# A change to a kernel

A Trainium2 kernel in raw Bass. Each change is traced through the code before it is run; then its result is given, and at the end why.

## The inputs

From the reference program:

~~~python
D_MODEL = 1024
BATCH = 1
SEQ = 512
DEPTH = 1
DEC_BATCH = 8
DEC_SEQ = 4
PAST_LEN = 1024
PAGE_SIZE = 128
D_CONV = D_MODEL // 2
CONV_W = 31
N_HEADS = 16
HEAD_DIM = D_MODEL // N_HEADS
N_KV_HEADS = 4
KV_GROUP = N_HEADS // N_KV_HEADS
IDX_HEADS = 8
IDX_DIM = 64
TOPK_MAX = 256
Q_BLOCK = 128
ROPE_THETA = 500000.0
ROPE_FRAC = 4
PEER_HEADS = 8
PEER_NKEYS = 128
PEER_N_EXPERTS = PEER_NKEYS * PEER_NKEYS
PEER_DQ = 128
PEER_TOPK = 16
PEER_BLOCK = 128
ALPHA = (2.0 * DEPTH) ** 0.25
BETA = (8.0 * DEPTH) ** -0.25
LN_EPS = 1e-5
kernel_name = 'gated_conformer_dsa_peer_decoder_step'
_gather_rows = jax.vmap(lambda a, i: jnp.take(a, i, axis=0))
_drawn_inputs = setup_inputs
def setup_inputs(seed: int = 0) -> dict:
    key = jax.random.key(seed)
    ks = jax.random.split(key, 24)
    n_pages = PAST_LEN // PAGE_SIZE
    n_used = DEC_BATCH * n_pages
    n_pool = n_used + max(1, n_used // 4)
    nrm = lambda k, shape: jax.random.normal(k, shape, dtype=jnp.float32)
    sizes, _ = _proj_layout()
    col_scale = jnp.concatenate([jnp.full((s,), sc, dtype=jnp.float32) for s, sc in
                                 zip(sizes, (1.0, 1.0, 1.0, BETA, 1.0, 1.0, 1.0, 1.0, 1.0))])
    page_table = jax.random.permutation(ks[0], n_pool)[:n_used].reshape(DEC_BATCH, n_pages).astype(jnp.int32)
    return {
        'x_prompt': nrm(ks[1], (BATCH, SEQ, D_MODEL)),
        'x_sample': nrm(ks[2], (DEC_BATCH, DEC_SEQ, D_MODEL)),
        'cache_k': nrm(ks[3], (n_pool, PAGE_SIZE, N_KV_HEADS, HEAD_DIM)),
        'cache_v': nrm(ks[4], (n_pool, PAGE_SIZE, N_KV_HEADS, HEAD_DIM)) * BETA,
        'cache_kidx': nrm(ks[5], (n_pool, PAGE_SIZE, IDX_DIM)),
        'state_conv': nrm(ks[6], (DEC_BATCH, CONV_W - 1, D_CONV)) * 0.5,
        'page_table': page_table,
        'w_in': nrm(ks[7], (D_MODEL, sum(sizes))) * D_MODEL ** -0.5 * col_scale,
        'conv_w': nrm(ks[8], (CONV_W, D_CONV)) * CONV_W ** -0.5,
        'conv_b': nrm(ks[9], (D_CONV,)) * 0.01,
        'conv_ln_g': 1.0 + 0.05 * nrm(ks[10], (D_CONV,)),
        'conv_ln_b': 0.01 * nrm(ks[11], (D_CONV,)),
        'w_conv_out': nrm(ks[12], (D_CONV, D_MODEL)) * D_CONV ** -0.5 * BETA,
        'w_out': nrm(ks[13], (D_MODEL, D_MODEL)) * D_MODEL ** -0.5 * BETA,
        'ln1_g': 1.0 + 0.05 * nrm(ks[14], (D_MODEL,)),
        'ln1_b': 0.01 * nrm(ks[15], (D_MODEL,)),
        'peer_w_query': nrm(ks[16], (D_MODEL, PEER_HEADS, PEER_DQ)) * D_MODEL ** -0.5,
        'peer_keys1': nrm(ks[17], (PEER_HEADS, PEER_NKEYS, PEER_DQ // 2)) * (PEER_DQ // 2) ** -0.5,
        'peer_keys2': nrm(ks[18], (PEER_HEADS, PEER_NKEYS, PEER_DQ // 2)) * (PEER_DQ // 2) ** -0.5,
        'peer_u': nrm(ks[19], (PEER_N_EXPERTS, D_MODEL)) * D_MODEL ** -0.5,
        'peer_v': nrm(ks[20], (PEER_N_EXPERTS, D_MODEL)) * BETA,
        'ln2_g': 1.0 + 0.05 * nrm(ks[21], (D_MODEL,)),
        'ln2_b': 0.01 * nrm(ks[22], (D_MODEL,)),
    }
def setup_inputs(seed=0):
    import zlib
    import numpy as np
    out = dict(_drawn_inputs(seed))
    spreads = {}
    factors = {'conv_b': 4.539, 'conv_ln_b': 6.29, 'ln2_b': 5.67}
    for name, (base, spread) in spreads.items():
        noise = np.random.default_rng([zlib.crc32(name.encode()), seed]).standard_normal(out[name].shape)
        drawn = base * np.exp(spread * noise) if base else spread * noise
        out[name] = __import__('jax').numpy.asarray(drawn.astype(out[name].dtype))
    for name, factor in factors.items():
        out[name] = (out[name] * factor).astype(out[name].dtype)
    return out
~~~

## The kernel

This version passes the check below. Parts that the changes do not touch are left out, as marked.

~~~python
from contextlib import ExitStack
import itertools
import numpy as np
import concourse.bass as bass
from concourse import mybir
F32 = mybir.dt.float32
U32 = mybir.dt.uint32
I32 = mybir.dt.int32
ALU = mybir.AluOpType
ACT = mybir.ActivationFunctionType
AX = mybir.AxisListType
P = 128
D_MODEL = 1024
SEQ = 512
N_TILES = SEQ // P
DEC_BATCH, DEC_SEQ = 8, 4
N_SAMPLE = DEC_BATCH * DEC_SEQ
N_TOKENS = SEQ + N_SAMPLE
PAST_LEN, PAGE = 1024, 128
N_PAGES = PAST_LEN // PAGE
N_POOL = 80
D_CONV, CONV_W = 512, 31
N_HEADS, HEAD_DIM, N_KV = 16, 64, 4
KV_GROUP = N_HEADS // N_KV
D_KV = N_KV * HEAD_DIM
IDX_HEADS, IDX_DIM = 8, 64
# ... lines 27 to 30 left out
PEER_HEADS, PEER_NKEYS, PEER_DQ, PEER_TOPK = 8, 128, 128, 16
SLOTS = PEER_HEADS * PEER_TOPK
ALPHA = 2.0 ** 0.25
LN_EPS = 1e-5
ATT_SCALE = HEAD_DIM ** -0.5
IDX_SCALE = (IDX_HEADS * IDX_DIM) ** -0.5
KC = D_MODEL // P
CC = D_CONV // P
# ... lines 39 to 41 left out
Z_A, Z_B = 0, D_CONV
Z_Q = Z_B + D_CONV
Z_K = Z_Q + N_HEADS * HEAD_DIM
Z_QI = Z_K + D_KV
Z_KI = Z_QI + IDX_HEADS * IDX_DIM
Z_V = Z_KI + IDX_DIM
Z_WI = Z_V + D_KV
Z_GC = Z_WI + IDX_HEADS
Z_GA = Z_GC + D_MODEL
Z_COLS = Z_GA + D_MODEL
N_ROT = (Z_V - Z_Q) // HEAD_DIM
HEAD_AT = [(2 * (i // 8) + i % 2) * KV_GROUP + i // 2 % KV_GROUP for i in range(N_HEADS)]
BLK = 512
N_BLK = Z_COLS // BLK
BLK_REST = Z_COLS - N_BLK * BLK
PLACES, W_PLACES, END_PLACES = 11, 6, 8
QUAD, N_QUADS, LONE = 32, 4, 2
CONV_PARAMS = CONV_W + 3
QB = 2 * DEC_SEQ
HALF = P // 2
DEC_PAIRS = DEC_BATCH // 2
S_HEADS = PEER_HEADS // 4
# ... lines 64 to 66 left out
def _build(nc, io, ctx):
# ... lines 68 to 76 left out
        def link(self, ins):
            self.until(self.mark(ins))
    def sb(name, cols, parts=P, dt=F32):
        return ctx.enter_context(nc.sbuf_tensor(name, [parts, cols], dt))
# ... lines 81 to 84 left out
    ident = sb("ident_s", P)
    conv_p = sb("conv_p", CC * CONV_PARAMS)
    rope = sb("rope_s", 2 * ROPE_DIM)
    zt = sb("zt", Z_COLS)
# ... lines 89 to 100 left out
    soft = soft_score[:, 0:2048]
# ... lines 102 to 104 left out
    conv_acc = sb("conv_acc", D_CONV)
    causal = conv_acc
    U_COLS = CC * (P + CONV_W - 1)
# ... lines 108 to 111 left out
    h_of = [late[:, 0:1024], uah[:, U_COLS + D_MODEL:]]
# ... lines 113 to 118 left out
    g_of = [late[:, 2304:2432], late[:, 2432:2560]]
    rings = sb("rings", PLACES * D_MODEL)
    rope_tmp = soft[:, 0:2 * N_ROT * ROPE_DIM]
    bank = [ctx.enter_context(nc.psum_tensor(f"bank{i}", [P, BLK], F32)) for i in range(4)]
    acc = ctx.enter_context(nc.psum_tensor("acc", [P, D_MODEL], F32))
    wide = ctx.enter_context(nc.psum_tensor("wide", [P, D_MODEL], F32))
# ... lines 125 to 131 stand in the diff
    xT_1 = rings[:, 4 * D_MODEL:5 * D_MODEL].rearrange("p (c n) -> p c n", c=KC)
    xT_2 = rings[:, 5 * D_MODEL:6 * D_MODEL].rearrange("p (c n) -> p c n", c=KC)
# ... lines 134 to 142 left out
    wco = w_conv_out[:, :].rearrange("p (c n) -> p c n", c=CC)
    wou = w_out[:, :].rearrange("p (c n) -> p c n", c=KC)
    wqu = w_query[:, :].rearrange("p (c n) -> p c n", c=KC)
    pk = peer_keys[:, :].rearrange("p (h n) -> p h n", h=PEER_HEADS)
# ... lines 147 to 153 left out
    ln_gb = soft[:, :].rearrange("p (b n) -> p b n", b=2)
    uT3 = uT[:, :].rearrange("p (c n) -> p c n", c=CC)
    ca3 = conv_acc[:, :].rearrange("p (c n) -> p c n", c=CC)
    cy3 = ca3
# ... lines 158 to 160 left out
    aT3 = actT[:, :].rearrange("p (c n) -> p c n", c=KC)
# ... lines 162 to 164 left out
    sk_s = zt[:, 0:512].rearrange("p (h s n) -> p h s n", h=S_HEADS, s=2)
    sk = zt[:, 0:2048].rearrange("p (h s n) -> p h s n", h=PEER_HEADS, s=2)
    cand = zt[:, 2048:4096].rearrange("p (h n) -> p h n", h=PEER_HEADS)
    onehot = queries[:, 0:2 * PEER_TOPK * PEER_TOPK]
    qhT = queries[:, 512:1536].rearrange("p (h n) -> p h n", h=PEER_HEADS)
# ... lines 170 to 181 left out
    quarter = small[:, 784:816]
# ... lines 183 to 187 left out
    stats = small[:, 64:76]
    mean_var = small[:, 76:78]
    rstd = small[:, 78:79]
# ... lines 191 to 195 left out
    logits = small[:, 256:384]
    z_bank = [acc[:, 0:BLK], acc[:, BLK:], wide[:, 0:BLK], wide[:, BLK:]]
    q_rows = zt[:, Z_GC:Z_GC + D_MODEL]
    key_bank = [*t_bank, *s_bank]
    def sem(name):
        return ctx.enter_context(nc.semaphore(name))
    xT_in = sem("xT_in")
    xT_b_in = sem("xT_b_in")
    z_rest_in = sem("z_rest_in")
# ... lines 205 to 217 left out
    rows_out = sem("rows_out")
# ... lines 219 to 239 left out
    conv_mm = sem("conv_mm")
    gates_ready = sem("gates_ready")
    merged = sem("merged")
    m_trans = sem("m_trans")
    m_copied = sem("m_copied")
    out_mm = sem("out_mm")
    x_in = sem("x_in")
    h_ready = sem("h_ready")
    ln2_in = sem("ln2_in")
    h_trans = sem("h_trans")
    h_copied = sem("h_copied")
    pq_mm = sem("pq_mm")
    pq_copied = sem("pq_copied")
    q_trans = sem("q_trans")
    q_copied = sem("q_copied")
    key_mm = sem("key_mm")
    key_copied = sem("key_copied")
    logits_ready = sem("logits_ready")
    exp_ready = sem("exp_ready")
    var_ready = sem("var_ready")
    std_ready = sem("std_ready")
# ... lines 261 to 268 left out
    h_added = sem("h_added")
# ... lines 270 to 284 left out
    scratch = sem("scratch")
    scratch_in = sem("scratch_in")
# ... lines 287 to 291 left out
    w_query_back = sem("w_query_back")
# ... lines 293 to 300 left out
    s_qbd = sem("s_qbd")
# ... lines 302 to 308 left out
    s_rows = sem("s_rows")
    sel_in = sem("sel_in")
# ... lines 311 to 316 stand in the diff
    smp_k = [[u[:, r * KV_COLS:(r + 1) * KV_COLS] for r in range(2)] for u in key_units]
# ... lines 318 to 326 left out
    smp_e = vrows[0:N_SAMPLE, :].rearrange("p (b n) -> p b n", b=DEC_BATCH)
# ... lines 328 to 331 left out
    smp_sel = conv_acc[:, P + 64:2 * P].rearrange("p (r n) -> p r n", r=2)
    smp_taps = soft_score[:, 2560:2560 + 2 * DEC_BATCH * CONV_W].rearrange("p (c b k) -> p c b k", c=2, b=DEC_BATCH)
    smp_qbd = soft_score[:, 2184:2440].rearrange("p (r j n) -> p r j n", r=2, j=2)
# ... lines 335 to 341 stand in the diff
    smp_uTf = queries[:, 0:CC * DEC_BATCH * 34]
    smp_uT = smp_uTf.rearrange("p (c b n) -> p c b n", c=CC, b=DEC_BATCH)
# ... lines 344 to 354 stand in the diff
    LAST = N_TILES - 1
    Q_SLOTS = SLOTS // 4
# ... lines 357 to 360 left out
    def fetches():
# ... lines 362 to 368 stand in the diff
            for k in range(SLOW_U):
                order += [("u", t, k), ("v", t - 1, done + 2 * k), ("v", t - 1, done + 2 * k + 1)]
# ... lines 371 to 386 left out
        for at, (table, tile, number) in FETCHES:
# ... lines 388 to 399 left out
    CLOCK_T = ((0.0, 0.0), (0.012, 10.0), (0.02, 12.0), (0.05, 22.0), (0.09, 36.0), (0.2, 75.0), (0.48, 160.0),
# ... lines 401 to 407 stand in the diff
        start = step_at(t - 1) + FRONT_LAG if t >= 2 else 0.0
# ... lines 409 to 438 left out
    Z_EARLY = 7 * BLK
    def loads_of(t):
        return 48 * t + 32
    def rows_stored(t):
        return 48 * t + 48 + (16 if t == LAST else 0) if t < S_T else 48 * N_TILES + 16 + 80
    AT_IDX, AT_TOPK, AT_ATT, AT_TAIL, AT_PEER = 0.05, 0.09, 0.20, 0.48, 0.71
    AT_S_SUM, AT_S_TOPK, AT_S_ATT, AT_S_TAIL, AT_S_END = 0.04, 0.21, 0.48, 0.84, 1.18
    S_ROUNDS, S_PER_ROUND = 2, 4
    S_IDX_STEP = (AT_S_TOPK - AT_S_SUM) / S_ROUNDS
    S_ATT_STEP = (AT_S_TAIL - AT_S_ATT) / (DEC_PAIRS + 0.2)
# ... lines 449 to 457 left out
        last, landed, age, order = [None] * PLACES, [0] * PLACES, [0] * PLACES, None
# ... lines 459 to 473 left out
    def place_of(t):
        return 1 if t == S_T else t % 2
    def conv_at(x, n):
        return x if n == P else AT_S_TOPK + 0.04 + (x - AT_TAIL) * 2.5
    def tap_at(k):
        return AT_ATT + 0.004 + 0.126 * k / CONV_W
    def taps_before(t):
# ... lines 481 to 486 stand in the diff
            self.at = next(pieces, None)
# ... lines 488 to 491 left out
        while any(x.at is not None for x in strands):
# ... lines 493 to 499 left out
    def _(sp):
# ... lines 501 to 516 left out
        def second_pass():
            for k in range(N_HALVES):
# ... lines 519 to 527 left out
                if k == 1:
                    for j, dst in enumerate((xT_1, xT_2)):
                        sp.dma_start(dst, io["xT_b"][:, :, j * P:(j + 1) * P]).then_inc(xT_b_in, 16)
# ... lines 531 to 537 stand in the diff
            if t == 1:
                sp.wait_ge(projected_b, N_TARGETS * N_HALVES)
            if t >= 2:
                sp.wait_ge(h_added, t - 1)
            sp.dma_start(h_of[t % 2][0:n, :], x_rows).then_inc(x_in, 16)
            sp.dma_start(ln_gb[0:n], io["ln1"].partition_broadcast(n)).then_inc(x_in, 16)
# ... lines 544 to 589 left out
        def page(b, j):
            at = b * N_PAGES + j
            return sp.value_load(page_s[0:1, at:at + 1], min_val=0, max_val=N_POOL - 1)
        def index_pages(r):
            for k in range(S_PER_ROUND):
                pages = [page(S_PER_ROUND * r + k, j) for j in range(N_PAGES)]
                rows = slice(IDX_DIM * (k % 2), IDX_DIM * (k % 2) + IDX_DIM)
# ... lines 597 to 599 left out
        def front_sample():
# ... lines 601 to 618 stand in the diff
                         io["state_conv"][:, DEC_SEQ:, :]).then_inc(rows_out, 16)
            sp.wait_ge(roped, S_T + 1)
            sp.dma_start(io["k_sample"], zt[0:n, Z_K:Z_K + D_KV]).then_inc(rows_out, 16)
# ... lines 622 to 627 left out
            sp.wait_ge(s_idx_mm, S_ROUNDS)
            sp.dma_start(smp_vnew, zs[S_T, 0:n, Z_V:Z_V + D_KV].rearrange("(b q) n -> q b n", q=DEC_SEQ)).then_inc(vnew_in, 16)
            def store_pair(p):
# ... lines 631 to 640 stand in the diff
                    for j in range(N_PAGES):
                        sp.dma_start(smp_k[p % 2][r][:, j * D_KV:(j + 1) * D_KV],
# ... lines 643 to 654 left out
            for p in range(DEC_PAIRS - 1):
# ... lines 656 to 662 left out
                else:
                    for ready, cols in ((s_qk, slice(0, 2 * KV_COLS)), (s_pv, slice(2 * KV_COLS, 4 * KV_COLS))):
                        sp.wait_ge(ready, p + 1)
                        sp.dma_start(w_query[:, cols], io["w_query"][:, cols]).then_inc(w_query_back, 16)
                store_pair(p)
# ... lines 668 to 684 stand in the diff
            sp.dma_start(h_of[1][n * k:n * (k + 1), :], h_s).then_inc(scratch_in, 16)
        sp.wait_ge(h_copied, 2 * S_T + 2)
# ... lines 687 to 695 left out
        for dst in (uT, kT, kiT, vrows):
            nc.gpsimd.memset(dst, 0.0).then_inc(s_zero, 1)
        nc.gpsimd.memset(zero, 0.0).then_inc(s_zero, 1)
        for dst, src in ((ident, "ident"), (conv_p, "conv_params")):
# ... lines 700 to 723 left out
        for ready, dst, src in ((6, w_conv_out, "w_conv_out"), (12, w_out, "w_out"), (18, peer_keys, "peer_keys"),
                                (18, w_query, "w_query")):
# ... lines 726 to 741 left out
    def _(act):
        chain = Chain(act, act_chain)
# ... lines 744 to 764 left out
        def store_blocks():
            for g in range(N_TARGETS * (N_BLK + 1)):
# ... lines 767 to 778 left out
                if sample:
                    for q in range(N_QUADS):
                        act.dma_start(zs[S_T, 0:N_SAMPLE, i * BLK + q * n:i * BLK + (q + 1) * n],
                                      stage[QUAD * q:QUAD * (q + 1), :]).then_inc(z_stored_b[1], 16)
                else:
                    act.dma_start(zs[1 + j, :, i * BLK:i * BLK + width], stage).then_inc(z_stored_b[j % 2], 16)
# ... lines 785 to 796 stand in the diff
        def transposed_indices(u, n):
# ... lines 798 to 801 left out
        def deviation(number, n):
            act.wait_ge(var_ready, number + 1)
            nc.scalar.activation(rstd[0:n, :], mean_var[0:n, 1:2], ACT.Sqrt).then_inc(std_ready, 1)
# ... lines 805 to 822 left out
        def tail(t, n):
            quarters = lambda x: x[:, :].rearrange("p (c n) -> p c n", c=4)[:, :, 0:n]
            for r in range(2):
                yield tail_at(0.552 + 0.003 * r, n)
                act.wait_ge(m_trans, 2 * t + r + 1)
                nc.scalar.copy(aT3[:, 4 * r:4 * r + 4, 0:n], quarters(t_bank[r])).then_inc(m_copied, 1)
            yield tail_at(0.622, n)
            act.wait_ge(out_mm, t + 1)
            deviation(2 * t + 1, n)
            for r in range(2):
                yield tail_at(0.642 + 0.003 * r, n)
                act.wait_ge(h_trans, 2 * t + r + 1)
                nc.scalar.copy(aT3[:, 4 * r:4 * r + 4, 0:n], quarters(t_bank[r])).then_inc(h_copied, 1)
            for r in range(2):
                yield tail_at(0.671 + 0.020 * r, n)
                act.wait_ge(pq_mm, 2 * t + r + 1)
                nc.scalar.copy(q_rows[0:n, r * BLK:(r + 1) * BLK], s_bank[r][0:n, :]).then_inc(pq_copied, 1)
            for r in range(2):
                yield tail_at(0.694 + 0.002 * r, n)
# ... lines 842 to 862 stand in the diff
            step = (hi - lo) / n_groups
            def exp(g):
                act.wait_ge(maxed, before + g + 1)
                for k in range(per):
                    at, cols = g * per + k, slice(k * seen, (k + 1) * seen)
# ... lines 868 to 929 left out
        def front_sample():
# ... lines 931 to 946 left out
            for c in range(CC):
                last = nc.scalar.copy(smp_uT[:, c, :, CONV_W - 1:],
# ... lines 949 to 954 stand in the diff
                if r:
# ... lines 956 to 973 left out
            for p in range(DEC_PAIRS):
# ... lines 975 to 984 left out
                for j, (src, lo, hi) in enumerate(((t_bank[1], 0, 4), (wide[:, 0:BLK], 4, 8))):
# ... lines 986 to 988 left out
                        act.wait_ge(s_pv, p)
# ... lines 990 to 996 stand in the diff
            nc.scalar.activation(gelu_a[:, 0:n], dots[:, 0:n], ACT.Gelu).then_inc(gelued, 1)
# ... lines 998 to 1037 left out
    def _(pe):
# ... lines 1039 to 1100 left out
        def product(dst, n, lhs, rhs, chunks, done, lo, hi):
            for half in range(2):
                for c in range(chunks):
                    yield lo + (hi - lo) * (half * chunks + c) / (2 * chunks)
                    last = nc.tensor.matmul(dst[0:n, half * BLK:(half + 1) * BLK], lhs[:, c, 0:n],
# ... lines 1106 to 1111 stand in the diff
                    last = nc.tensor.transpose(t_bank[r][:, c * P:c * P + n], src[0:n, (4 * r + c) * P:(4 * r + c + 1) * P],
                                               ident[0:n, 0:n])
                last.then_inc(done, 1)
        def conv(t, n):
# ... lines 1116 to 1132 left out
            else:
# ... lines 1134 to 1140 stand in the diff
            halves(zt[:, Z_GC:Z_GC + D_MODEL], n, m_trans)
            yield tail_at(0.558, n)
            pe.wait_ge(m_copied, 2 * t + 2)
# ... lines 1144 to 1150 left out
            pe.wait_ge(h_copied, 2 * t + 2)
# ... lines 1152 to 1159 stand in the diff
                        yield tail_at(0.65 + 0.02 * r + 0.0025 * c, n)
                    last = nc.tensor.matmul(s_bank[r][0:n, :], aT3[:, c, 0:n], wqu[:, c, r * BLK:(r + 1) * BLK],
                                            start=(c == 0), stop=(c == KC - 1))
                last.then_inc(pq_mm, 1)
            yield tail_at(0.692, n)
            pe.wait_ge(pq_copied, 2 * t + 2)
# ... lines 1166 to 1181 stand in the diff
                    last = nc.tensor.matmul(key_bank[j][0:n, i * PEER_NKEYS:(i + 1) * PEER_NKEYS], qhT[rows, hd, 0:n],
                                            pk[rows, hd, :], start=True, stop=True)
                last.then_inc(key_mm, 1)
# ... lines 1185 to 1301 left out
        def front_sample():
# ... lines 1303 to 1332 left out
            for r in range(S_ROUNDS):
# ... lines 1334 to 1348 left out
                for (_, dst, _, width), rectified in zip(spans, smp_relu):
                    last = nc.tensor.matmul(dst[0:n, 0:width], smp_wb[r], rectified,
                                            start=(r == 0 and width == BLK), stop=(r == S_ROUNDS - 1),
                                            skip_group_check=True)
                last.then_inc(s_idx_sum, 1)
# ... lines 1354 to 1360 stand in the diff
                    if i == 2 and p:
                        pe.wait_ge(s_ptc, 3 * p)
                    for j in range(3):
# ... lines 1364 to 1370 stand in the diff
                                lhs, rhs = smp_qbd[:, r, j - 1, :], smp_knew[:, j - 1, b * DEC_SEQ:(b + 1) * DEC_SEQ]
                            last = nc.tensor.matmul(dst[rows, 0:width], lhs, rhs, start=(j == 0), stop=(j == 2),
                                                    skip_group_check=True)
# ... lines 1374 to 1377 left out
            for p in range(DEC_PAIRS):
                at = AT_S_ATT + p * S_ATT_STEP
# ... lines 1380 to 1396 left out
                for j in range(N_PAGES + 1):
                    for r in range(2):
                        rows, values = (P, smp_v[p % 2][r][j]) if j < N_PAGES else (DEC_SEQ, smp_vnew[:, 2 * p + r, :])
                        last = nc.tensor.matmul(wide[HALF * r:HALF * (r + 1), BLK:BLK + D_KV],
# ... lines 1401 to 1407 stand in the diff
            if v == 0:
# ... lines 1409 to 1411 left out
            if v == S_T:
                pe.wait_ge(h_rows_in, 16 * N_QUADS)
                for k in range(N_QUADS):
                    rows = slice(QUAD * k, QUAD * (k + 1))
# ... lines 1416 to 1460 left out
    def _(dve):
        chains = [Chain(dve, x) for x in dve_chain]
        ln2 = Chain(dve, ln2_chain)
        V = nc.vector
# ... lines 1465 to 1494 left out
        def norm(chain, dst, src, n, width, number, second=False):
            st, mv, rs = (f_stats, f_mean_var, f_rstd) if second else (stats, mean_var, rstd)
            k = width // BLK
            for i in range(k):
                m = chain.mark(V.bn_stats(st[0:n, 6 * i:6 * i + 6], src[0:n, i * BLK:(i + 1) * BLK]))
            chain.until(m)
            chain.link(V.bn_aggr(mv[0:n, :], st[0:n, 0:6 * k]))
            V.tensor_scalar(mv[0:n, 1:2], mv[0:n, 1:2], LN_EPS, None,
                            ALU.add).then_inc(var2_ready if second else var_ready, 1)
            dve.wait_ge(std2_ready if second else std_ready, number + 1)
            chain.link(V.reciprocal(rs[0:n, :], rs[0:n, :]))
            return V.tensor_scalar(dst[0:n, :], src[0:n, 0:width], mv[0:n, 0:1], rs[0:n, :], ALU.subtract, ALU.mult)
        def conv(t, n):
# ... lines 1508 to 1512 left out
            if t:
                dve.wait_ge(gates_ready, t)
# ... lines 1515 to 1542 stand in the diff
                for side in range(2):
                    yield tail_at(at + 0.2 * span * side, tokens_here)
# ... lines 1545 to 1687 left out
        def front_sample():
# ... lines 1689 to 1717 left out
            yield from merge(conv(S_T, n),
                             (take_top(chain, smp_score, TOPK_SAMPLE // 8, AT_S_TOPK + 0.001, AT_S_ATT - 0.02)))
# ... lines 1720 to 1725 stand in the diff
                V.tensor_reduce(smp_stat[:, 1:2], s_bank[1][:, :], AX.X, ALU.max)
# ... lines 1727 to 1731 left out
            for p in range(DEC_PAIRS):
# ... lines 1733 to 1741 left out
                if p:
# ... lines 1743 to 1750 stand in the diff
            if v:
                dve.wait_ge(w_trans, v)
            gates = g_of[place_of(v)]
            V.tensor_tensor(w_v[:, 0:n], gelu_a[:, 0:n], gates[:, 0:n], ALU.mult).then_inc(weighted, 1)
        def dot(t, s):
# ... lines 1756 to 1762 stand in the diff
            V.tensor_tensor_reduce(out=ring[:, place, :], in0=ring[:, place, :], in1=h, scale=1.0,
# ... lines 1764 to 1804 left out
def kernel(**inputs):
# ... lines 1806 to 1827 left out
    keys = np.concatenate([a["peer_keys1"].transpose(2, 0, 1), a["peer_keys2"].transpose(2, 0, 1)], 0)
# ... lines 1829 to 1836 left out
    choose = (n[None, None, :] == batch[None, :, None] * DEC_SEQ + (n % DEC_SEQ)[:, None, None]).astype(f)
# ... lines 1838 to 1861 left out
        "quarter": np.tile(np.eye(N_SAMPLE, dtype=f), (4, 1)),
# ... lines 1863 to 1885 left out
    io = {}
    for name, array in arrays.items():
        io[name] = nc.dram_tensor(name, array.shape, mybir.dt.from_np(array.dtype), kind="ExternalInput").ap()
    for name, shape in outputs.items():
        io[name] = nc.dram_tensor(name, shape, F32, kind="ExternalOutput").ap()
# ... lines 1891 to 1904 left out
~~~

## The check

Each version is built for the chip and then run in the instruction-level simulator with its race detector on. The run must end, and the outputs must be finite and agree with the reference within bounds. A version can fail by a data race, a semaphore race, a deadlock, NaN or inf, wrong values, a read of memory that it has not written, or a refusal by the build. The simulator fills memory that was never written with NaN and refuses most reads of bytes that still belong to an earlier tile. The race detector takes semaphore waits and drains, with what follows from them, as order. Queue order serves between TensorE's matmuls and transposes, except in the row-tile case below; on another engine it does not order a compute instruction's write after an earlier compute instruction's read, whatever the distance. It also counts as data races, when nothing orders them, two engines on one PSUM bank and 32-partition quadrant, reads included; two matmuls from different row tiles of one tiling mode into one bank and quadrant; and two Pool instructions in which different Q7 cores both read or both write the same 16 partitions, the cores being counted from each operand's start partition. A wait on an engine's compute instruction covers its earlier compute instructions. Most reads of SBUF or PSUM bytes last written under another tensor's name are refused, padding included.

## Change 1, to the kernel above

~~~diff
--- before.py
+++ after.py
@@ -125,7 +125,7 @@
     s_bank = bank[0:2]
     t_bank = bank[2:4]
     zs = nc.dram_tensor("z_rows", (N_TILES + 1, P, Z_COLS), F32, kind="Internal").ap()
-    att_s = nc.dram_tensor("att_sample", (DEC_BATCH, HALF, HEAD_DIM), F32, kind="Internal").ap()
+    att_s = nc.dram_tensor("att_sample", (N_KV, N_SAMPLE, D_KV), F32, kind="Internal").ap()
     h_s = nc.dram_tensor("h_sample", (N_SAMPLE, D_MODEL), F32, kind="Internal").ap()
     N_HALVES = 2 * N_BLK + 1
     xT_0 = rings[:, 8 * D_MODEL:9 * D_MODEL].rearrange("p (c n) -> p c n", c=KC)
@@ -311,6 +311,9 @@
     s_wi = sem("s_wi")
     s_wit = sem("s_wit")
     s_zero = sem("s_zero")
+    s_same = sem("s_same")
+    s_part = sem("s_part")
+    s_whole = sem("s_whole")
     K_COLS = L_SAMPLE
     KV_COLS = PAST_LEN * D_KV // P
     key_units = [w_query[:, 0:2 * KV_COLS], w_conv_out[:, :]]
@@ -335,7 +338,7 @@
     def query_block(rows, r, half):
         at = 2184 + P * r + N_HEADS * half
         j_apart = soft_score[rows, at:at + 2 * 96].rearrange("p (j n) -> p j n", j=2)
-        return j_apart[:, :, 0:N_HEADS].rearrange("p j (h q) -> p j h q", q=DEC_SEQ)
+        return j_apart[:, :, 0:N_HEADS].rearrange("p j (q h) -> p j h q", q=DEC_SEQ)
     smp_o = conv_acc[:, 256:512]
     smp_score = uah[0:N_SAMPLE, 0:K_COLS]
     smp_relu = [late[:, 0:BLK], late[:, BLK:2 * BLK], uah[:, K_COLS:K_COLS + DEC_SEQ]]
@@ -344,11 +347,16 @@
     smp_qiT = kiT[:, 96:352]
     smp_pt = queries[:, 0:1152].rearrange("p (t n) -> p t n", t=N_PAGES + 1)
     smp_qall = queries[:, 1152:1472].rearrange("p (j h n) -> p j h n", j=2, h=KV_GROUP)
+    smp_bias_of = zt[0:N_SAMPLE, Z_QI:Z_QI + DEC_BATCH * HALF].rearrange("p (b n) -> p b n", b=DEC_BATCH)
     smp_causal = small[0:N_SAMPLE, 168:168 + DEC_SEQ]
     smp_stat = small[:, 176:190]
     smp_acc3 = conv_acc[:, 0:CC * N_SAMPLE].rearrange("p (c b n) -> p c b n", c=CC, b=DEC_BATCH)
     smp_acc = conv_acc[:, 0:CC * N_SAMPLE].rearrange("p (c n) -> p c n", c=CC)
     page_s = small[0:1, 192:192 + DEC_BATCH * N_PAGES].bitcast(I32)
+    same_token = conv_acc[:, P:2 * P]
+    gc_s, ga_s, att_of_s = (zt[:, z:z + D_KV] for z in (Z_GC, Z_GA, Z_Q))
+    h_q = h_of[0][:, 0:D_KV]
+    ln_q = soft[:, 0:2 * D_KV].rearrange("p (b n) -> p b n", b=2)
     S_T = N_TILES
     block = ctx.enter_context(nc.Block())
     GROUPS = 6
@@ -362,7 +370,7 @@
         for k in range(SLOTS):
             yield 176.0 + 2.4 * min(k, 64) + 1.9 * max(k - 64, 0), ("u", 0, k)
         for i in range(EARLY_V[0]):
-            yield 470.0 + 1.4 * i, ("v", 0, i)
+            yield 457.0 + 1.5 * i, ("v", 0, i)
         for t in range(1, N_TILES):
             order = []
             done = EARLY_V[t - 1]
@@ -401,7 +409,7 @@
                (0.497, 165.0), (0.51, 168.0), (0.537, 177.0), (0.541, 178.0), (0.549, 181.0), (0.558, 185.0),
                (0.56, 186.0), (0.618, 204.0), (0.63, 209.0), (0.638, 212.0), (0.648, 215.0), (0.65, 216.0),
                (0.69, 234.0), (0.70, 238.0), (0.71, 241.0), (0.982, 340.0), (1.0, 344.0))
-    CLOCK_S = ((0.0, 0.0), (0.04, 32.0), (0.21, 68.0), (0.48, 190.0), (0.84, 290.0), (1.18, 360.0), (1.3, 375.0))
+    CLOCK_S = ((0.0, 0.0), (0.04, 32.0), (0.21, 68.0), (0.48, 190.0), (0.84, 288.0), (1.18, 333.0), (1.3, 348.0))
     FRONT_LAG, FINISH_LAG, LN2_LAG = 103.0, 318.0, 20.0
     def timed(pieces, t):
         clock = (CLOCK_0, CLOCK_1)[t] if t < 2 else CLOCK_T if t < S_T else CLOCK_S
@@ -481,6 +489,10 @@
         return (t - 1) * CONV_W
     def tail_at(x, n):
         return x if n == P else AT_S_TAIL + (x - 0.54) * (AT_S_END - AT_S_TAIL) / (1.0 - 0.54)
+    def quarter_rows(q):
+        return slice(N_SAMPLE * q, N_SAMPLE * (q + 1))
+    def quarter_cols(q, at=0):
+        return slice(at + D_KV * q, at + D_KV * (q + 1))
     class Strand:
         def __init__(self, pieces):
             self.pieces = pieces
@@ -531,7 +543,7 @@
         def tile_loads(t, n):
             if t:
                 sp.wait_ge(routed, heads_routed(t - 1))
-            early = Z_EARLY if t == 1 else Z_COLS
+            early = Z_EARLY if t == 1 else Z_COLS if t < S_T else Z_GC
             sp.dma_start(zt[0:n, 0:early], zs[t, 0:n, 0:early]).then_inc(z_loaded, 16)
             sp.dma_start(rope[0:n, :], io["rope"][t, 0:n, :]).then_inc(z_loaded, 16)
         def norm_loads(t, n, x_rows):
@@ -601,18 +613,22 @@
             n = N_SAMPLE
             yield 0.0
             tile_loads(S_T, n)
+            for q in range(N_QUADS):
+                for z in (Z_GC, Z_GA):
+                    sp.dma_start(zt[quarter_rows(q), z:z + D_KV],
+                                 zs[S_T, 0:n, quarter_cols(q, z)]).then_inc(z_rest_in, 16)
             sp.dma_start(smp_causal, io["causal_sample"]).then_inc(z_loaded, 16)
             sp.dma_start(smp_uTf, io["state_T"]).then_inc(page_in, 16)
             sp.dma_start(vrows[0:n, :], io["spread"]).then_inc(page_in, 16)
+            for k in range(S_PER_ROUND):
+                sp.dma_start(smp_sel[N_SAMPLE * k:N_SAMPLE * (k + 1)],
+                             io["choose"].rearrange("p (r k n) -> p r k n", r=S_ROUNDS,
+                                                    k=S_PER_ROUND)[:, :, k, :]).then_inc(sel_in, 16)
             sp.wait_ge(table_in, 16)
             sp.wait_ge(y_stored, 16 * (N_TILES - 2))
             for r in range(S_ROUNDS):
                 index_pages(r)
             sp.wait_ge(u_ready, S_T + 1)
-            for k in range(S_PER_ROUND):
-                sp.dma_start(smp_sel[N_SAMPLE * k:N_SAMPLE * (k + 1)],
-                             io["choose"].rearrange("p (r k n) -> p r k n", r=S_ROUNDS,
-                                                    k=S_PER_ROUND)[:, :, k, :]).then_inc(sel_in, 16)
             sp.dma_start(io["conv_sample"][:, CONV_W - 1 - DEC_SEQ:, :],
                          zt[0:n, Z_A:Z_A + D_CONV]).then_inc(rows_out, 16)
             sp.dma_start(io["conv_sample"][:, 0:CONV_W - 1 - DEC_SEQ, :],
@@ -631,10 +647,9 @@
                 sp.wait_ge(s_o, p + 1)
                 for r in range(2):
                     for g in range(N_KV):
-                        rows = slice(N_HEADS * g, N_HEADS * (g + 1))
-                        sp.dma_start(att_s[2 * p + r, rows, :],
-                                     smp_o[HALF * r + rows.start:HALF * r + rows.stop,
-                                           HEAD_DIM * g:HEAD_DIM * (g + 1)]).then_inc(s_rows, 16)
+                        at, b = HALF * r + N_HEADS * g, 2 * p + r
+                        sp.dma_start(att_s[g, b * DEC_SEQ:(b + 1) * DEC_SEQ, :].rearrange("q (h d) -> (q h) d", d=HEAD_DIM),
+                                     smp_o[at:at + N_HEADS, HEAD_DIM * g:HEAD_DIM * (g + 1)]).then_inc(s_rows, 16)
             def load_keys(p):
                 for r in range(2):
                     pages = [page(2 * p + r, j) for j in range(N_PAGES)]
@@ -668,17 +683,20 @@
             yield AT_S_TAIL - 0.01
             store_pair(DEC_PAIRS - 1)
             sp.wait_ge(s_rows, 128 * DEC_PAIRS)
-            for b in range(DEC_BATCH):
-                rows = att_s[b].rearrange("(h q) d -> q h d", q=DEC_SEQ)
-                dst = zt[b * DEC_SEQ:(b + 1) * DEC_SEQ, Z_Q:Z_Q + D_MODEL].rearrange("q (h d) -> q h d", h=N_HEADS)
-                sp.dma_start(dst, rows).then_inc(scratch_in, 16)
-            norm_loads(S_T, n, io["x_rows"][S_T, 0:n, :])
+            for g in range(N_KV):
+                sp.dma_start(att_of_s[quarter_rows(g)], att_s[g]).then_inc(scratch_in, 16)
+            sp.wait_ge(h_added, S_T - 1)
+            for q in range(N_QUADS):
+                sp.dma_start(h_q[quarter_rows(q)], io["x_rows"][S_T, 0:n, quarter_cols(q)]).then_inc(x_in, 16)
+                sp.dma_start(ln_q[quarter_rows(q)],
+                             io["ln1"][:, quarter_cols(q)].partition_broadcast(n)).then_inc(x_in, 16)
         run(first_pass(), second_pass(), *(timed(front(t), t) for t in range(N_TILES)), timed(front_sample(), S_T),
             *(finish(t, ln2_soft, soft[:, 0:D_MODEL]) for t in range(LAST - 1)), finish(LAST - 1, ln2_ring, y_ring))
         n = N_SAMPLE
         sp.wait_ge(h_ready, S_T + 1)
-        sp.dma_start(h_s, h_of[0][0:n, :]).then_inc(scratch, 16)
-        sp.wait_ge(scratch, 16)
+        for q in range(N_QUADS):
+            sp.dma_start(h_s[:, quarter_cols(q)], h_q[quarter_rows(q)]).then_inc(scratch, 16)
+        sp.wait_ge(scratch, 16 * N_QUADS)
         sp.wait_ge(weighted, N_TILES)
         sp.wait_ge(h_added, N_TILES)
         for k in range(4):
@@ -785,12 +803,17 @@
         def gates(t, n):
             act.wait_ge(z_loaded, loads_of(t))
             nc.scalar.activation(zt[0:n, Z_B:Z_B + D_CONV], zt[0:n, Z_B:Z_B + D_CONV], ACT.Sigmoid).then_inc(sig_b, 1)
-            if t != 1:
+            if t not in (1, S_T):
                 merge_gates(t, n)
         def merge_gates(t, n):
             if t == 1:
                 act.wait_ge(z_rest_in, 16)
-            nc.scalar.activation(zt[0:n, Z_GC:], zt[0:n, Z_GC:], ACT.Sigmoid).then_inc(gates_ready, 1)
+            if t == S_T:
+                act.wait_ge(z_rest_in, 16 * (1 + 2 * N_QUADS))
+                nc.scalar.activation(gc_s, gc_s, ACT.Sigmoid)
+                nc.scalar.activation(ga_s, ga_s, ACT.Sigmoid).then_inc(gates_ready, 1)
+            else:
+                nc.scalar.activation(zt[0:n, Z_GC:], zt[0:n, Z_GC:], ACT.Sigmoid).then_inc(gates_ready, 1)
         def copy_group(g, dst, src):
             act.wait_ge(transposed, g + 1)
             nc.scalar.copy(dst, src).then_inc(t_copied, 1)
@@ -842,21 +865,15 @@
                 act.wait_ge(q_trans, 2 * t + r + 1)
                 nc.scalar.copy(qhT[:, 4 * r:4 * r + 4, 0:n], quarters(t_bank[r])).then_inc(q_copied, 1)
             act.wait_ge(rows_out, rows_stored(t))
-            for j in range(2 if t == S_T else 4):
+            for j in range(4):
                 yield tail_at(0.705, n)
-                if t == S_T:
-                    act.wait_ge(key_mm, 4 * t + j + 1)
-                    nc.scalar.copy(sk_s[:, :, j, :], key_bank[j][:, 0:S_HEADS * PEER_NKEYS].rearrange(
-                        "p (h n) -> p h n", h=S_HEADS)).then_inc(key_copied, 1)
-                else:
-                    if j == 0:
-                        act.wait_ge(key_mm, 4 * t + 4)
-                    nc.scalar.copy(sk[:, 4 * (j // 2):4 * (j // 2) + 4, j % 2, :],
-                                   key_bank[j][:, :].rearrange("p (h n) -> p h n", h=4)).then_inc(key_copied, 1)
+                if j == 0:
+                    act.wait_ge(key_mm, 4 * t + 4)
+                nc.scalar.copy(sk[:, 4 * (j // 2):4 * (j // 2) + 4, j % 2, :],
+                               key_bank[j][:, :].rearrange("p (h n) -> p h n", h=4)).then_inc(key_copied, 1)
             yield tail_at(0.985, n)
             act.wait_ge(logits_ready, t + 1)
-            slots = Q_SLOTS if t == S_T else SLOTS
-            nc.scalar.activation(g_of[place_of(t)][:, 0:slots], logits[:, 0:slots], ACT.Exp).then_inc(exp_ready, 1)
+            nc.scalar.activation(g_of[t % 2][:, :], logits[:, :], ACT.Exp).then_inc(exp_ready, 1)
         def attention(t, lo, hi):
             seen, per = (t + 1) * P, heads_per_group(t, N_HEADS)
             n_groups, before = N_HEADS // per, att_before(t)
@@ -949,6 +966,12 @@
                                       t_bank[0][:, c * n:(c + 1) * n].rearrange("p (b q) -> p b q", b=DEC_BATCH))
             last.then_inc(t_copied, 1)
             act.wait_ge(t_copied, base + 5)
+            merge_gates(S_T, n)
+            for g in range(N_KV):
+                heads = smp_bias_of[:, :, N_HEADS * g:N_HEADS * (g + 1)].rearrange("p b (q h) -> p b q h", q=DEC_SEQ)
+                last = nc.scalar.copy(heads, smp_e[:, :, 0:DEC_SEQ].unsqueeze(3).to_broadcast(
+                    [n, DEC_BATCH, DEC_SEQ, KV_GROUP]))
+            last.then_inc(s_qbd, 1)
             for r in range(S_ROUNDS):
                 yield AT_S_SUM + (r + 0.3) * S_IDX_STEP
                 act.wait_ge(s_idx_mm, r + 1)
@@ -990,7 +1013,37 @@
                     nc.scalar.copy(smp_pt[:, lo:hi, :], src[:, :].rearrange("p (t n) -> p t n", t=4)).then_inc(s_ptc, 1)
                 act.wait_ge(s_pt, p * 3 + 3)
                 nc.scalar.copy(smp_pt[0:DEC_SEQ, 8, :], t_bank[0][0:DEC_SEQ, P:2 * P]).then_inc(s_ptc, 1)
-            yield from tail(S_T, n)
+            yield from tail_sample()
+        def tail_sample():
+            t, n = S_T, N_SAMPLE
+            quarters = lambda x: x[:, :].rearrange("p (c n) -> p c n", c=4)[:, :, 0:n]
+            for r in range(2):
+                yield tail_at(0.552 + 0.003 * r, n)
+                act.wait_ge(m_trans, 2 * t + r + 1)
+                nc.scalar.copy(aT3[:, 4 * r:4 * r + 4, 0:n], quarters(t_bank[r])).then_inc(m_copied, 1)
+            yield tail_at(0.622, n)
+            act.wait_ge(out_mm, t + 1)
+            deviation(2 * t + 1, P)
+            for r in range(2):
+                yield tail_at(0.642 + 0.003 * r, n)
+                act.wait_ge(h_trans, 2 * t + r + 1)
+                nc.scalar.copy(aT3[:, 4 * r:4 * r + 4, 0:n], quarters(t_bank[r])).then_inc(h_copied, 1)
+            yield tail_at(0.671, n)
+            act.wait_ge(pq_mm, 2 * t + 1)
+            nc.scalar.copy(gc_s, s_bank[0][:, 0:D_KV]).then_inc(pq_copied, 1)
+            for r in range(2):
+                yield tail_at(0.694 + 0.002 * r, n)
+                act.wait_ge(q_trans, 2 * t + r + 1)
+                nc.scalar.copy(qhT[:, 4 * r:4 * r + 4, 0:n], quarters(t_bank[r])).then_inc(q_copied, 1)
+            act.wait_ge(rows_out, rows_stored(t))
+            for j in range(2):
+                yield tail_at(0.705, n)
+                act.wait_ge(key_mm, 4 * t + j + 1)
+                nc.scalar.copy(sk_s[:, :, j, :], key_bank[j][:, 0:S_HEADS * PEER_NKEYS].rearrange(
+                    "p (h n) -> p h n", h=S_HEADS)).then_inc(key_copied, 1)
+            yield tail_at(0.985, n)
+            act.wait_ge(logits_ready, t + 1)
+            nc.scalar.activation(g_of[1][:, 0:Q_SLOTS], logits[:, 0:Q_SLOTS], ACT.Exp).then_inc(exp_ready, 1)
         def activations(v):
             n = Q_SLOTS if v == S_T else SLOTS
             act.wait_ge(dotted, dots_before(v) + n)
@@ -1106,6 +1159,55 @@
                                             rhs[:, c, half * BLK:(half + 1) * BLK], start=(c == 0),
                                             stop=(c == chunks - 1))
             last.then_inc(done, 1)
+        def product_sample(dst, lhs, rhs, chunks, done, lo, hi):
+            for c in range(chunks):
+                yield lo + (hi - lo) * c / chunks
+                for q in range(N_QUADS):
+                    last = nc.tensor.matmul(dst[quarter_rows(q), 0:D_KV], lhs[:, c, 0:N_SAMPLE], rhs[:, c, quarter_cols(q)],
+                                            start=(c == 0), stop=(c == chunks - 1), skip_group_check=True)
+            last.then_inc(done, 1)
+        def halves_sample(src, done):
+            for r in range(2):
+                for c in range(4):
+                    rows = quarter_rows(2 * r + c // 2)
+                    last = nc.tensor.matmul(t_bank[r][:, c * P:c * P + N_SAMPLE], src[rows, c % 2 * P:(c % 2 + 1) * P],
+                                            ident[rows, rows], start=True, stop=True)
+                last.then_inc(done, 1)
+        def tail_sample():
+            t, n = S_T, N_SAMPLE
+            yield tail_at(0.549, n)
+            pe.wait_ge(merged, t + 1)
+            halves_sample(gc_s, m_trans)
+            yield tail_at(0.558, n)
+            pe.wait_ge(m_copied, 2 * t + 2)
+            yield from product_sample(wide, aT3, wou, KC, out_mm, tail_at(0.56, n), tail_at(0.6, n))
+            pe.wait_ge(s_same, 1)
+            for i in range(2):
+                yield tail_at(0.625 + 0.004 * i, n)
+                pe.wait_ge(s_part, i + 1)
+                nc.tensor.matmul(s_bank[1][:, i:i + 1], same_token, mean_var[:, i:i + 1],
+                                 start=True, stop=True).then_inc(s_whole, 1)
+            yield tail_at(0.638, n)
+            pe.wait_ge(h_ready, t + 1)
+            halves_sample(h_q, h_trans)
+            yield tail_at(0.648, n)
+            pe.wait_ge(h_copied, 2 * t + 2)
+            pe.wait_ge(w_query_back, 32)
+            yield from product_sample(s_bank[0], aT3, wqu, KC, pq_mm, tail_at(0.65, n), tail_at(0.685, n))
+            yield tail_at(0.692, n)
+            pe.wait_ge(pq_copied, 2 * t + 1)
+            halves_sample(gc_s, q_trans)
+            yield tail_at(0.70, n)
+            pe.wait_ge(q_copied, 2 * t + 2)
+            for j in range(2):
+                rows = slice(64 * j, 64 * j + 64)
+                for i in range(S_HEADS):
+                    for k in range(N_QUADS):
+                        hd = S_HEADS * k + i
+                        last = nc.tensor.matmul(
+                            key_bank[j][QUAD * k:QUAD * (k + 1), i * PEER_NKEYS:(i + 1) * PEER_NKEYS],
+                            qhT[rows, hd, 0:n], pk[rows, hd, :], start=True, stop=True, skip_group_check=True)
+                last.then_inc(key_mm, 1)
         def halves(src, n, done):
             for r in range(2):
                 for c in range(4):
@@ -1134,7 +1236,10 @@
                 pe.wait_ge(s_summed_out, 1)
             if t == 0:
                 pe.wait_ge(weights_in["w_conv_out"], 16)
-            yield from product(wide, n, cy3, wco, CC, conv_mm, conv_at(0.51, n), conv_at(0.537, n))
+            if n == P:
+                yield from product(wide, n, cy3, wco, CC, conv_mm, conv_at(0.51, n), conv_at(0.537, n))
+            else:
+                yield from product_sample(wide, cy3, wco, CC, conv_mm, conv_at(0.51, n), conv_at(0.52, n))
         def tail(t, n):
             yield tail_at(0.549, n)
             pe.wait_ge(merged, t + 1)
@@ -1152,8 +1257,6 @@
             if t == 0:
                 pe.wait_ge(weights_in["w_query"], 16)
                 pe.wait_ge(weights_in["peer_keys"], 16)
-            if n == N_SAMPLE:
-                pe.wait_ge(w_query_back, 32)
             for r in range(2):
                 for c in range(KC):
                     if c % 2 == 0:
@@ -1166,16 +1269,7 @@
             halves(q_rows, n, q_trans)
             yield tail_at(0.70, n)
             pe.wait_ge(q_copied, 2 * t + 2)
-            for j in range(2 if t == S_T else 0):
-                rows = slice(64 * j, 64 * j + 64)
-                for i in range(S_HEADS):
-                    for k in range(N_QUADS):
-                        hd = S_HEADS * k + i
-                        last = nc.tensor.matmul(
-                            key_bank[j][QUAD * k:QUAD * (k + 1), i * PEER_NKEYS:(i + 1) * PEER_NKEYS],
-                            qhT[rows, hd, 0:n], pk[rows, hd, :], start=True, stop=True, skip_group_check=True)
-                last.then_inc(key_mm, 1)
-            for j in range(0 if t == S_T else 4):
+            for j in range(4):
                 rows = slice(64 * (j % 2), 64 * (j % 2) + 64)
                 for i in range(4):
                     hd = 4 * (j // 2) + i
@@ -1354,7 +1448,7 @@
             yield from conv(S_T, n)
             def scores(p, at, step):
                 pe.wait_ge(k_in[p % 2], 256 * (p // 2) + 256)
-                pe.wait_ge(s_qbd, p + 1)
+                pe.wait_ge(s_qbd, p + 2)
                 for i, (dst, _, col, width) in enumerate(spans):
                     if i:
                         yield at + step * i
@@ -1364,7 +1458,7 @@
                         for r in range(2):
                             b, rows = 2 * p + r, slice(HALF * r, HALF * (r + 1))
                             if j == 0:
-                                lhs, rhs = smp_e[:, b, 0:HALF], smp_score[:, col:col + width]
+                                lhs, rhs = smp_bias_of[:, b, :], smp_score[:, col:col + width]
                             elif width == BLK:
                                 lhs, rhs = smp_qbd[:, r, j - 1, :], smp_k4[p % 2][r][:, j - 1, col // PAGE:(col + width) // PAGE, :]
                             else:
@@ -1401,7 +1495,7 @@
                                                 smp_pt[0:rows, j, HALF * r:HALF * (r + 1)], values, start=(j == 0),
                                                 stop=(j == N_PAGES), skip_group_check=True)
                 last.then_inc(s_pv, 1)
-            yield from tail(S_T, n)
+            yield from tail_sample()
         def weights_T(v):
             acc_v = wide if v == S_T else acc
             pe.wait_ge(weighted, v + 1)
@@ -1515,28 +1609,58 @@
             else:
                 dve.wait_ge(z_taken, N_BLK + 1)
             dve.wait_ge(conv_mm, t + 1)
-            gc = zt[0:n, Z_GC:Z_GC + D_MODEL]
-            chain.link(V.tensor_tensor(gc, gc, wide[0:n, :], ALU.mult))
-        def tail(t, tokens_here):
-            chain, n = chains[t], tokens_here
-            att, gc, ga = (zt[0:n, z:z + D_MODEL] for z in (Z_Q, Z_GC, Z_GA))
-            yield tail_at(0.541, tokens_here)
+            gc, product = (zt[:, Z_GC:Z_GC + D_MODEL], wide[:, :]) if n == P else (gc_s, wide[:, 0:D_KV])
+            chain.link(V.tensor_tensor(gc, gc, product, ALU.mult))
+        def tail(t, n):
+            chain = chains[t]
+            att, gc, ga = (zt[:, z:z + D_MODEL] for z in (Z_Q, Z_GC, Z_GA))
+            yield tail_at(0.541, n)
             chain.link(V.tensor_tensor(ga, ga, att, ALU.mult))
             V.tensor_tensor(gc, gc, ga, ALU.add).then_inc(merged, 1)
-            yield tail_at(0.62, tokens_here)
+            yield tail_at(0.62, n)
             dve.wait_ge(out_mm, t + 1)
             dve.wait_ge(x_in, 32 * t + 32)
-            h_t = h_of[t % 2]
-            h = h_t[0:n, :]
-            chain.link(V.scalar_tensor_tensor(h, h, ALPHA, wide[0:n, :], ALU.mult, ALU.add))
-            chain.link(norm(chain, h_t, h_t, n, D_MODEL, 2 * t + 1))
-            yield tail_at(0.63, tokens_here)
-            chain.link(V.tensor_tensor(h, h, ln_gb[0:n, 0, :], ALU.mult))
-            V.tensor_tensor(h, h, ln_gb[0:n, 1, :], ALU.add).then_inc(h_ready, 1)
+            h = h_of[t % 2]
+            chain.link(V.scalar_tensor_tensor(h, h, ALPHA, wide[:, :], ALU.mult, ALU.add))
+            chain.link(norm(chain, h, h, P, D_MODEL, 2 * t + 1))
+            yield tail_at(0.63, n)
+            chain.link(V.tensor_tensor(h, h, ln_gb[:, 0, :], ALU.mult))
+            V.tensor_tensor(h, h, ln_gb[:, 1, :], ALU.add).then_inc(h_ready, 1)
+            yield from routing(t, n)
+        def tail_sample():
+            t, n, chain = S_T, N_SAMPLE, chains[S_T]
+            yield tail_at(0.541, n)
+            chain.link(V.tensor_tensor(ga_s, ga_s, att_of_s, ALU.mult))
+            V.tensor_tensor(gc_s, gc_s, ga_s, ALU.add).then_inc(merged, 1)
+            yield tail_at(0.62, n)
+            dve.wait_ge(out_mm, t + 1)
+            dve.wait_ge(x_in, 32 * t + 32 * N_QUADS)
+            chain.link(V.scalar_tensor_tensor(h_q, h_q, ALPHA, wide[:, 0:D_KV], ALU.mult, ALU.add))
+            chain.link(V.bn_stats(stats[:, 0:6], h_q))
+            V.bn_aggr(mean_var, stats[:, 0:6]).then_inc(s_part, 1)
+            yield tail_at(0.626, n)
+            dve.wait_ge(s_whole, 1)
+            apart, square = smp_stat[:, 10:11], smp_stat[:, 11:12]
+            mean = smp_stat[:, 12:13]
+            chain.link(V.tensor_scalar(mean, s_bank[1][:, 0:1], 1.0 / N_QUADS, None, ALU.mult))
+            chain.link(V.tensor_tensor(apart, mean_var[:, 0:1], mean, ALU.subtract))
+            chain.link(V.tensor_tensor(square, apart, apart, ALU.mult))
+            V.tensor_tensor(mean_var[:, 1:2], mean_var[:, 1:2], square, ALU.add).then_inc(s_part, 1)
+            dve.wait_ge(s_whole, 2)
+            V.tensor_scalar(mean_var[:, 1:2], s_bank[1][:, 1:2], 1.0 / N_QUADS, LN_EPS, ALU.mult,
+                            ALU.add).then_inc(var_ready, 1)
+            dve.wait_ge(std_ready, 2 * t + 2)
+            chain.link(V.reciprocal(rstd, rstd))
+            chain.link(V.tensor_scalar(h_q, h_q, mean, rstd, ALU.subtract, ALU.mult))
+            chain.link(V.tensor_tensor(h_q, h_q, ln_q[:, 0, :], ALU.mult))
+            V.tensor_tensor(h_q, h_q, ln_q[:, 1, :], ALU.add).then_inc(h_ready, 1)
+            yield from routing(t, n)
+        def routing(t, tokens_here):
+            chain, n = chains[t], P
             yield tail_at(AT_PEER, tokens_here)
             dve.wait_ge(key_copied, 4 * t + (2 if t == S_T else 4))
             e, gate = e_of[place_of(t)], g_of[place_of(t)]
-            heads, keys, n = (S_HEADS, sk_s, P) if t == S_T else (PEER_HEADS, sk, n)
+            heads, keys = (S_HEADS, sk_s) if t == S_T else (PEER_HEADS, sk)
             for hd in range(heads):
                 lo, span = PEER_TOPK * hd, 0.034 * PEER_HEADS / heads
                 at = AT_PEER + span * hd
@@ -1720,6 +1844,8 @@
             chain.link(V.tensor_scalar(smp_score, smp_score, TAKEN_LIMIT, MASKED, ALU.is_gt, ALU.mult))
             new = smp_score[:, PAST_LEN:]
             V.tensor_tensor(new, new, smp_causal, ALU.add).then_inc(s_bias, 1)
+            V.tensor_copy(same_token.rearrange("p (q n) -> p q n", q=N_QUADS),
+                          quarter.unsqueeze(1).to_broadcast([P, N_QUADS, n])).then_inc(s_same, 1)
             def maximum(b):
                 dve.wait_ge(s_qk, b + 1)
                 V.tensor_reduce(smp_stat[:, 0:1], s_bank[0][:, :], AX.X, ALU.max)
@@ -1743,8 +1869,8 @@
                     dve.wait_ge(s_rows, 128 * p)
                 V.tensor_scalar(smp_o, wide[:, BLK:BLK + D_KV], smp_stat[:, 9:10], None, ALU.mult).then_inc(s_o, 1)
             yield AT_S_TAIL
-            dve.wait_ge(scratch_in, 16 * DEC_BATCH)
-            yield from tail(S_T, n)
+            dve.wait_ge(scratch_in, 16 * N_KV)
+            yield from tail_sample()
         def weigh(v):
             n = Q_SLOTS if v == S_T else SLOTS
             dve.wait_ge(gelued, v + 1)
@@ -1756,7 +1882,7 @@
             place, landed, _ = HOMES["u", t, s]
             h = h_of[place_of(t)]
             if t == S_T and s == 0:
-                dve.wait_ge(scratch_in, 16 * (DEC_BATCH + 4))
+                dve.wait_ge(scratch_in, 16 * (N_KV + 4))
             dve.wait_ge(row_in[place], landed)
             if s == 0 and t:
                 dve.wait_ge(gelued, t)
~~~

### Trace

1. Hunks in order.
- `att_s` becomes (4, 32, 256).
- New semaphores `s_same`, `s_part`, `s_whole`.
- `query_block` order goes from "(h q)" to "(q h)".
- `smp_bias_of` = `zt[0:32, Z_QI:Z_QI+512]`.
- New views: `same_token` = `conv_acc[:, 128:256]`, `gc_s`/`ga_s`/`att_of_s` (256 columns, 128 partitions), `h_q`, `ln_q`.
- Fetch and clock constants; helpers `quarter_rows`, `quarter_cols`.
- SP: the sample load stops at `Z_GC`; 8 gate DMAs on `z_rest_in`; the `smp_sel` loads move above `u_ready`; `store_pair` is re-laid; 4 loads on `scratch_in`; 8 on `x_in`; 4 stores on `scratch`.
- ACT: `merge_gates` for `S_T`; `tail` loses the sample branch; bias copies increment `s_qbd`; `tail_sample`.
- PE: `product_sample`, `halves_sample`, `tail_sample`, `conv` branch, `s_qbd` wait p+2, lhs `smp_bias_of`.
- DVE: `conv`, `tail`, `tail_sample`, `routing`, the `same_token` copy, `scratch_in` counts.

2. Counts.
- `z_loaded`: two DMAs in `tile_loads` plus `smp_causal`, unchanged.
- `z_rest_in`: 8 new DMAs give 128, and the wait is `16 * (1 + 2 * N_QUADS)` = 144, which takes tile 1's 16 as given. Tile 1's wait for 16 comes before the sample DMAs, which follow `sp.wait_ge(routed, heads_routed(t - 1))`.
- `x_in`: 4 tiles × 32 = 128, plus 8 × 16 = 256; the wait is 32·4 + 32·4 = 256.
- `scratch`: 4 × 16 = 64, matched.
- `scratch_in`: 64 for the attention rows, then 128 at `16 * (N_KV + 4)`.
- `pq_mm` and `pq_copied`: 8 from the tiles plus one; both waits are 2t+1 = 9.
- `m_trans`, `h_trans`, `q_trans`: two increments each, waits 9 and 10.
- `std_ready`: `deviation(9, P)` waits `var_ready` 10, DVE waits 10.

All totals agree.

3. `halves_sample`, row tiles. The line is `rows = quarter_rows(2 * r + c // 2)`, output `t_bank[r][:, c * P:c * P + N_SAMPLE]`, lhsT `src[rows, ...]` (K = 32, M = 128), rhs `ident[rows, rows]` (N = 32).
- r=0, c=0: partitions 0–31, `t_bank[0]` columns 0–31.
- r=0, c=1: partitions 0–31, columns 128–159.
- r=0, c=2: partitions 32–63, `t_bank[0]` columns 256–287.
- r=0, c=3: partitions 32–63, columns 384–415.
- r=1: partitions 64–95 for c=0,1 and 96–127 for c=2,3, all into `t_bank[1]`.

The Trainium skill, "TensorE: Matmul & The Clock Gate", states that the row tile is set by where `lhsT` and `rhs` start in SBUF, and that K=32 slices at partitions 32i run concurrently. So c=1 is row tile 0 and c=2 is row tile 32, in the same 32×128 tiling mode. Both write all four quadrants of `bank[2]`, a single 2 KiB bank of 512 fp32.

Does anything order c=1 before c=2? The inner loop holds only the matmul. `last.then_inc(done, 1)` comes after c=3, and no `pe.wait_ge` or drain stands between them. The Trainium skill, "PSUM — Partial Sum Buffer", states that different row tiles may not use one bank at the same time, that software must synchronise them, and that disjoint columns do not help. The check excludes row tiles from queue order.

The replaced `halves` read `src[0:n]` with `ident[0:n, 0:n]`, always row tile 0. This is a new conflict, present on every schedule. It occurs in all three calls (`m_trans`, `h_trans`, `q_trans`) and in both banks, first at `halves_sample(gc_s, m_trans)`.

4. `product_sample`. The output is `dst[quarter_rows(q), 0:256]`, lhsT `lhs[:, c, 0:32]`, K = 128 from partition 0. The row tile is always 0 and the column tiles are 0, 32, 64, 96. Each q has `start=(c == 0)` in its own quadrant, and a start clears bits only on the quadrants written, so the four groups stay independent. 256 fp32 fit one bank. The key matmuls are moved code: j=0 uses rows 0–63 into `bank[2]`, j=1 rows 64–127 into `bank[3]`, separate banks.

5. `smp_sel` moved earlier. It writes `conv_acc[:, 192:256]`, formerly behind `sp.wait_ge(u_ready, S_T + 1)`. `conv_acc` is also `cy3` of tile 3, read by PE before `conv_mm`. It is now behind `routed` of tile 3, which follows tile 3's `merged`, itself after `conv_mm` 4, so those reads are covered. Whether a DVE write to `conv_acc` in the sample front comes between is in lines left out.

6. `same_token` overwrites `conv_acc[:, 128:256]`, including `smp_sel`. The DVE copy follows `take_top` and the merged `conv(S_T, n)`, which waits `conv_mm` 5. PE issues `last.then_inc(s_idx_sum, 1)` before `yield from conv(S_T, n)`, so earlier PE reads are covered; the reader of `smp_sel` itself is left out. `smp_acc` is columns 0–127 and `smp_o` 256–511, both disjoint. The writer of `quarter` is left out. PE reads after `pe.wait_ge(s_same, 1)`.

7. `smp_bias_of`. ACT writes `zt[0:32, Z_QI:Z_QI+512]` after `act.wait_ge(t_copied, base + 5)`; the readers of the index queries and the wait for `smp_e` on ACT are left out. `s_qbd` now has an extra incrementer. `pe.wait_ge(s_qbd, p + 2)` at p=0 needs 2. If the other incrementer could reach 2 without ACT's one the wait would be ambiguous; that incrementer is left out. ACT's increment precedes its index work, which the top-k needs.

8. Layer-norm exchange. PE writes `s_bank[1][:, 0:1]` after `s_part` 1 and DVE reads it after `s_whole` 1. The second matmul waits `s_part` 2, incremented by a DVE instruction after the `chain.link` of that read. DVE rewrites `mean_var[:, 1:2]` after `s_whole` 1 and again after `s_whole` 2, each time behind PE's read. Its read of `mean_var` from `bn_aggr` is covered through `s_part` 1 and `s_whole` 1. The total variance is the mean of (var + apart²) over four equal quarters, which is right. N=1 fp32 outputs are a new shape; the Trainium skill does not say they are refused.

9. Layout. `smp_o` row 16g + 4q + h goes to `att_s[g, 4b+q, 64h+d]`, so quarter g holds model columns 256g onward, matching `quarter_cols`. In `halves_sample` the chunk 4r+c equals 2·(quarter) + c%2, which matches `aT3`. The DVE two-input operations `ga_s`, `att_of_s`, `h_q`, `ln_q` all start at partition 0. `ln_q` lies in `soft`, and the waits that `norm_loads` held above its printed lines are partly left out; only `h_added` is repeated. The `att_of_s` load over `zt[:, Z_Q:Z_Q+256]` follows `s_rows` 512.

10. Weighing. Counts and indices close, so neither deadlock nor wrong values is forecast. No printed operand breaks a stated rule of its engine. Steps 5, 7 and 9 leave possible races in unseen lines, mostly of the same kind. Step 3 is certain from the printed lines: matmuls c=1 and c=2 of `halves_sample` come from row tiles 0 and 32, write one bank and the same quadrants, and have no wait between them. The forecast is a data race reported as a PSUM bank conflict on `t_bank[0]` at the first `halves_sample` call.

Verdict before the run: it fails with a data race (chance of passing: 10 in 100).

### Result

The version failed with a data race.

~~~text
PsumBankConflict: PSUM bank conflict (core 0): PE WRITE(bank2) and the earlier PE WRITE(bank2) both use PSUM bank 2, partitions 0-31, and nothing orders them: the earlier instruction is PE instruction #2779 and engine PE is only synchronized with PE instructions through #2765. PSUM collision: two Tensor Engine matmuls from different row tiles (stationary operands at SBUF partitions 0 and 32, tiling mode 32x128) write the same PSUM bank quadrant (partitions 0-127 and 0-127) without ordering. The PE array runs different row tiles of one tiling mode concurrently; on trn2 this is NRT error 1004 (PSUM_COLLISION) at 4 or more fp32 columns per matmul and silently wrong sums at 1-2 columns.
Prior Instruction I-12497 :  PE Matmult out=[dt.float32@bank2_set+128:[[512, 128], [1, 32]]] in=[dt.float32@ident_s_set:[[128, 32], [1, 32]], dt.float32@zt_set+3272:[[5192, 32], [1, 128]]] start_tensor_calc=True stop_tensor_calc=True tile_size=(32, 128) tile_position=(0, 0) 
Current Instruction I-12498 :  PE Matmult out=[dt.float32@bank2_set+256:[[512, 128], [1, 32]]] in=[dt.float32@ident_s_set+4128:[[128, 32], [1, 32]], dt.float32@zt_set+169288:[[5192, 32], [1, 128]]] start_tensor_calc=True stop_tensor_calc=True tile_size=(32, 128) tile_position=(32, 0) 
~~~

## Trying a fix

Step 3 found this fault. I-12497 is c=1 with `ident_s` at partition 0, I-12498 is c=2 at partition 32, and both write `bank2`. A repair must keep each bank to one row tile; contracting all 128 partitions does that for all three calls.

~~~diff
--- before.py
+++ after.py
@@ -1171,6 +1171,6 @@
                 for c in range(4):
                     rows = quarter_rows(2 * r + c // 2)
-                    last = nc.tensor.matmul(t_bank[r][:, c * P:c * P + N_SAMPLE], src[rows, c % 2 * P:(c % 2 + 1) * P],
-                                            ident[rows, rows], start=True, stop=True)
+                    last = nc.tensor.matmul(t_bank[r][:, c * P:c * P + N_SAMPLE], src[:, c % 2 * P:(c % 2 + 1) * P],
+                                            ident[:, rows], start=True, stop=True)
                 last.then_inc(done, 1)
         def tail_sample():
~~~

With K = 128 every matmul of `halves_sample` starts at partition 0, so one row tile writes each bank. The 32 columns `ident[:, rows]` select the same quarter and add zeros from the rest, exact for finite values; all four quarters of `gc_s` and `h_q` are written before the waits. Counts stay. The remaining risk is a race the first fault hid, such as around `quarter`, `ln_q` or `same_token`, whose other users are partly left out. Chance of passing: 72 in 100.

The patched version passed the check.

The run confirms that a full-height contraction removes the conflict, and no second fault showed; the patched version was not run on a chip. The patch cures the fault in all three calls. In return, every transpose now reads all four quarters, so all of them must be written and finite. "A repair must keep each bank to one row tile" is too strong: a semaphore wait between c=1 and c=2 would also have served.

## Why change 1 failed

The rule comes from the Trainium skill, "PSUM — Partial Sum Buffer": different row tiles must not write one bank × quadrant unsynchronised. The older `halves` always read from partition 0, a single row tile, so queue order served it.

A chip would be harmed: the skill reports error 1004 at 4 or more fp32 columns, and these matmuls write 32 (not run).

The trace in hindsight. Step 3 decided it. Its claim for `bank[3]` and the other two calls follows from the loop, but no run showed a conflict there.

Step 9 says "`smp_o` row 16g + 4q + h"; the row is 64r + 16g + 4q + h, from `at = HALF * r + N_HEADS * g`.

Step 9 also says that waits of `norm_loads` are partly left out. Both of its waits are printed, and for t = 4 only `h_added` at 3 applied, which the change repeats, so no wait was dropped there.

Steps 5, 6 and 7 rested on left-out lines, and step 8 left N=1 outputs open. The patched version keeps the moved `smp_sel` loads, `same_token`, the extra `s_qbd` increment, the `ln_q` loads and the N=1 matmuls, so the check objects to none of them. The trace named no second fault for certain, and the patched version showed none.

To carry over. When a change makes matmul operands start at different SBUF partitions (0, 32, 64, 96) with K below 128, list the row tile and output bank × quadrant of each consecutive matmul. Two row tiles of one tiling mode sharing one need a semaphore wait or an explicit drain between them, or must be kept from sharing it, for example by separate banks or quadrants, or by a single full-height instruction in place of each, whose added rows contribute zero.
